# HGRN sample-state decay and the query rotary add moved from the vector engine to GpSimd, with the state update deferred into the next head

A Trainium2 kernel in raw Bass, reviewed for correctness before it was run.

## The reference

~~~python
import jax, jax.numpy as jnp
from jax import lax
import numpy as np
D_MODEL = 1024
BATCH = 1
SEQ = 512
DEPTH = 2
DEC_BATCH = 8
DEC_SEQ = 16
PAST_LEN = 1024
CHUNK = 64
N_META = 16
Q_BLOCK = 128
EPS = 1e-6
MLA_HEADS = 8
QK_NOPE = 64
QK_ROPE = 32
V_HEAD = 64
Q_LORA = 256
KV_LORA = 128
ROPE_THETA = 10000.0
HG_HEADS = 4
HG_DK = 128
HG_DV = 128
D_FF = 2816
CONV_W = 3
MLA_WIDTH = MLA_HEADS * V_HEAD
HG_KW = HG_HEADS * HG_DK
HG_WIDTH = HG_HEADS * HG_DV
MIX_WIDTH = MLA_WIDTH + HG_WIDTH
IN_WIDTH = Q_LORA + KV_LORA + QK_ROPE + 2 * HG_KW + 2 * HG_WIDTH
kernel_name = 'hymba_mla_hgrn2_convglu_stream_step'
def rmsnorm(x, w):
    xf = x.astype(jnp.float32)
    y = xf * lax.rsqrt(jnp.mean(xf * xf, axis=-1, keepdims=True) + EPS)
    return (y * w.astype(jnp.float32)).astype(x.dtype)
def rope(x, pos):
    half = QK_ROPE // 2
    inv = ROPE_THETA ** (-jnp.arange(half, dtype=jnp.float32) / half)
    ang = pos.astype(jnp.float32)[:, None] * inv
    ang = ang.reshape((ang.shape[0],) + (1,) * (x.ndim - 3) + (half,))
    cos, sin = jnp.cos(ang), jnp.sin(ang)
    xf = x.astype(jnp.float32)
    x1, x2 = xf[..., :half], xf[..., half:]
    return jnp.concatenate([x1 * cos - x2 * sin, x1 * sin + x2 * cos], axis=-1).astype(x.dtype)
def split_in(z):
    sizes = (Q_LORA, KV_LORA, QK_ROPE, HG_KW, HG_KW, HG_WIDTH, HG_WIDTH)
    outs, off = [], 0
    for s in sizes:
        outs.append(z[..., off:off + s])
        off += s
    return outs
def mla_core(q_lat, q_pe, kv_lat, k_pe, q_pos, k_pos):
    scale = (QK_NOPE + QK_ROPE) ** -0.5
    s = (jnp.einsum('bthr,bsr->bhts', q_lat, kv_lat)
         + jnp.einsum('bthp,bsp->bhts', q_pe, k_pe)).astype(jnp.float32) * scale
    allowed = (q_pos // CHUNK)[:, None] >= (k_pos // CHUNK)[None, :]
    s = jnp.where(allowed[None, None], s, -jnp.inf)
    p = jax.nn.softmax(s, axis=-1).astype(kv_lat.dtype)
    return jnp.einsum('bhts,bsr->bthr', p, kv_lat)
def mla_prompt(q_lat, q_pe, kv_lat, k_pe, pos):
    L = q_lat.shape[1]
    outs = []
    for start in range(0, L, Q_BLOCK):
        stop = min(start + Q_BLOCK, L)
        last_chunk = (stop - 1 - N_META) // CHUNK
        kmax = min(L, N_META + (last_chunk + 1) * CHUNK)
        outs.append(mla_core(q_lat[:, start:stop], q_pe[:, start:stop], kv_lat[:, :kmax],
                             k_pe[:, :kmax], pos[start:stop], pos[:kmax]))
    return jnp.concatenate(outs, axis=1)
def hgrn_chunk(S, q, gl, k, v):
    C = q.shape[1]
    G = jnp.cumsum(gl, axis=1)
    G_last = G[:, -1]
    o_inter = jnp.einsum('bthk,bhkv->bthv', q * jnp.exp(G), S)
    tri = jnp.tril(jnp.ones((C, C), dtype=bool))
    diff = G[:, :, None] - G[:, None, :]
    decay = jnp.exp(jnp.where(tri[None, :, :, None, None], diff, -jnp.inf))
    A = jnp.einsum('bthk,btshk,bshk->bhts', q, decay, k)
    o = o_inter + jnp.einsum('bhts,bshv->bthv', A, v)
    S_new = jnp.exp(G_last)[..., None] * S + jnp.einsum('bshk,bshv->bhkv', k * jnp.exp(G_last[:, None] - G), v)
    return S_new, o
def hgrn2(hq, hf, hi, hg, lb, gain, S0, is_prompt):
    B, T, _ = hq.shape
    f32 = jnp.float32
    q = jax.nn.silu(hq.astype(f32)).reshape(B, T, HG_HEADS, HG_DK)
    zf = hf.astype(f32).reshape(B, T, HG_HEADS, HG_DK)
    lbh = lb.reshape(HG_HEADS, HG_DK)
    f = lbh + (1.0 - lbh) * jax.nn.sigmoid(zf)
    gl = jnp.log(f)
    k = (1.0 - lbh) * jax.nn.sigmoid(-zf)
    v = hi.astype(f32).reshape(B, T, HG_HEADS, HG_DV)
    S0 = S0.astype(f32)
    if is_prompt:
        n_pad = (-T) % CHUNK
        n_chunks = (T + n_pad) // CHUNK
        def to_chunks(a):
            a = jnp.pad(a, ((0, 0), (n_pad, 0), (0, 0), (0, 0)))
            return a.reshape(B, n_chunks, CHUNK, HG_HEADS, a.shape[-1]).swapaxes(0, 1)
        def step(S, xs):
            return hgrn_chunk(S, *xs)
        S_new, o = lax.scan(step, S0, (to_chunks(q), to_chunks(gl), to_chunks(k), to_chunks(v)))
        o = o.swapaxes(0, 1).reshape(B, n_chunks * CHUNK, HG_HEADS, HG_DV)[:, n_pad:]
    else:
        S_new, o = hgrn_chunk(S0, q, gl, k, v)
    o = rmsnorm(o, gain) * jax.nn.silu(hg.astype(f32).reshape(B, T, HG_HEADS, HG_DV))
    return o.reshape(B, T, HG_WIDTH).astype(hq.dtype), S_new
def token_mixers(h, pos, p, lb, kv_past, pe_past, past_pos, S0, is_prompt):
    B, T, _ = h.shape
    c_q, c_kv, k_pe, hq, hf, hi, hg = split_in(h @ p['w_in'])
    q = (rmsnorm(c_q, p['q_norm']) @ p['w_uq']).reshape(B, T, MLA_HEADS, QK_NOPE + QK_ROPE)
    q_nope = q[..., :QK_NOPE]
    q_pe = rope(q[..., QK_NOPE:], pos)
    kv_lat = rmsnorm(c_kv, p['kv_norm'])
    k_pe = rope(k_pe, pos)
    q_lat = jnp.einsum('bthd,rhd->bthr', q_nope, p['w_uk'])
    if is_prompt:
        o_lat = mla_prompt(q_lat, q_pe, kv_lat, k_pe, pos)
    else:
        o_lat = mla_core(q_lat, q_pe,
                         jnp.concatenate([kv_past.astype(kv_lat.dtype), kv_lat], axis=1),
                         jnp.concatenate([pe_past.astype(k_pe.dtype), k_pe], axis=1),
                         pos, jnp.concatenate([past_pos, pos]))
    o_a = jnp.einsum('bthr,rhd->bthd', o_lat, p['w_uv']).reshape(B, T, MLA_WIDTH)
    o_b, S_new = hgrn2(hq, hf, hi, hg, lb, p['hg_out_norm'], S0, is_prompt)
    y = jnp.concatenate([o_a, o_b], axis=-1) @ p['w_out']
    return y, kv_lat, k_pe, S_new
def conv_ffn(h, p, buf):
    u = h @ p['w_ffn_up']
    a, v = u[..., :D_FF], u[..., D_FF:]
    T = a.shape[1]
    ext = jnp.concatenate([buf.astype(a.dtype), a], axis=1)
    w = p['ffn_conv_w']
    c = p['ffn_conv_b'] + sum(ext[:, j:j + T] * w[j] for j in range(CONV_W))
    out = (jax.nn.silu(c) * v) @ p['w_ffn_down']
    return out, ext[:, -(CONV_W - 1):]
def layer(x, pos, p, lb, kv_past, pe_past, past_pos, S0, conv_buf, is_prompt):
    h = rmsnorm(x, p['norm_mix_pre'])
    mix, kv_lat, k_pe, S_new = token_mixers(h, pos, p, lb, kv_past, pe_past, past_pos, S0, is_prompt)
    x = x + rmsnorm(mix, p['norm_mix_post'])
    h = rmsnorm(x, p['norm_ffn_pre'])
    f, buf = conv_ffn(h, p, conv_buf)
    x = x + rmsnorm(f, p['norm_ffn_post'])
    return x, kv_lat, k_pe, S_new, buf
def setup_inputs(seed: int = 0) -> dict:
    key = jax.random.key(seed)
    ks = jax.random.split(key, 26)
    f32 = jnp.float32
    def nrm(k, shape, scale=1.0):
        return jax.random.normal(k, shape, f32) * scale
    def gain(k, shape):
        return 1.0 + 0.05 * jax.random.normal(k, shape, f32)
    return {
        'x_prompt': nrm(ks[0], (BATCH, SEQ, D_MODEL)),
        'x_sample': nrm(ks[1], (DEC_BATCH, DEC_SEQ, D_MODEL)),
        'cache_kv_latent': nrm(ks[2], (DEPTH, DEC_BATCH, PAST_LEN, KV_LORA)),
        'cache_k_rope': nrm(ks[3], (DEPTH, DEC_BATCH, PAST_LEN, QK_ROPE)),
        'state_hgrn': nrm(ks[4], (DEPTH, DEC_BATCH, HG_HEADS, HG_DK, HG_DV), 0.5),
        'state_ffn_conv': nrm(ks[5], (DEPTH, DEC_BATCH, CONV_W - 1, D_FF)),
        'meta_tokens': nrm(ks[6], (N_META, D_MODEL)),
        'w_in': nrm(ks[7], (DEPTH, D_MODEL, IN_WIDTH), D_MODEL ** -0.5),
        'norm_mix_pre': gain(ks[8], (DEPTH, D_MODEL)),
        'norm_mix_post': gain(ks[9], (DEPTH, D_MODEL)),
        'q_norm': gain(ks[10], (DEPTH, Q_LORA)),
        'kv_norm': gain(ks[11], (DEPTH, KV_LORA)),
        'w_uq': nrm(ks[12], (DEPTH, Q_LORA, MLA_HEADS * (QK_NOPE + QK_ROPE)), Q_LORA ** -0.5),
        'w_uk': nrm(ks[13], (DEPTH, KV_LORA, MLA_HEADS, QK_NOPE), KV_LORA ** -0.5),
        'w_uv': nrm(ks[14], (DEPTH, KV_LORA, MLA_HEADS, V_HEAD), KV_LORA ** -0.5),
        'hg_lower_bounds': 1.0 + 0.1 * jax.random.normal(ks[15], (DEPTH, HG_KW), f32),
        'hg_out_norm': gain(ks[16], (DEPTH, HG_DV)),
        'w_out': nrm(ks[17], (DEPTH, MIX_WIDTH, D_MODEL), MIX_WIDTH ** -0.5),
        'norm_ffn_pre': gain(ks[18], (DEPTH, D_MODEL)),
        'norm_ffn_post': gain(ks[19], (DEPTH, D_MODEL)),
        'w_ffn_up': nrm(ks[20], (DEPTH, D_MODEL, 2 * D_FF), D_MODEL ** -0.5),
        'ffn_conv_w': nrm(ks[21], (DEPTH, CONV_W, D_FF), CONV_W ** -0.5),
        'ffn_conv_b': nrm(ks[22], (DEPTH, D_FF), 0.01),
        'w_ffn_down': nrm(ks[23], (DEPTH, D_FF, D_MODEL), D_FF ** -0.5),
        'final_norm': gain(ks[24], (D_MODEL,)),
    }
def reference(x_prompt, x_sample, cache_kv_latent, cache_k_rope, state_hgrn, state_ffn_conv,
              meta_tokens, w_in, norm_mix_pre, norm_mix_post, q_norm, kv_norm, w_uq, w_uk, w_uv,
              hg_lower_bounds, hg_out_norm, w_out, norm_ffn_pre, norm_ffn_post, w_ffn_up,
              ffn_conv_w, ffn_conv_b, w_ffn_down, final_norm):
    lb_sm = jax.nn.softmax(hg_lower_bounds.astype(jnp.float32), axis=0)
    lb_all = jnp.cumsum(lb_sm, axis=0) - lb_sm[0]
    B = x_prompt.shape[0]
    Bs, Ts = x_sample.shape[0], x_sample.shape[1]
    meta = jnp.broadcast_to(meta_tokens.astype(x_prompt.dtype)[None], (B, N_META, D_MODEL))
    xp = jnp.concatenate([meta, x_prompt], axis=1)
    pos_p = jnp.arange(xp.shape[1], dtype=jnp.int32) - N_META
    past_pos = jnp.arange(cache_kv_latent.shape[2], dtype=jnp.int32)
    pos_s = cache_kv_latent.shape[2] + jnp.arange(Ts, dtype=jnp.int32)
    xs = x_sample
    p_kv, p_pe, p_S, p_buf = [], [], [], []
    s_kv, s_pe, s_S, s_buf = [], [], [], []
    for l in range(DEPTH):
        p = {'w_in': w_in[l], 'norm_mix_pre': norm_mix_pre[l], 'norm_mix_post': norm_mix_post[l],
             'q_norm': q_norm[l], 'kv_norm': kv_norm[l], 'w_uq': w_uq[l], 'w_uk': w_uk[l],
             'w_uv': w_uv[l], 'hg_out_norm': hg_out_norm[l], 'w_out': w_out[l],
             'norm_ffn_pre': norm_ffn_pre[l], 'norm_ffn_post': norm_ffn_post[l],
             'w_ffn_up': w_ffn_up[l], 'ffn_conv_w': ffn_conv_w[l], 'ffn_conv_b': ffn_conv_b[l],
             'w_ffn_down': w_ffn_down[l]}
        S0_p = jnp.zeros((B, HG_HEADS, HG_DK, HG_DV), jnp.float32)
        buf0_p = jnp.zeros((B, CONV_W - 1, D_FF), xp.dtype)
        xp, kv, pe, S, buf = layer(xp, pos_p, p, lb_all[l], None, None, None, S0_p, buf0_p, True)
        p_kv.append(kv); p_pe.append(pe); p_S.append(S); p_buf.append(buf)
        xs, kv, pe, S, buf = layer(xs, pos_s, p, lb_all[l], cache_kv_latent[l], cache_k_rope[l],
                                   past_pos, state_hgrn[l], state_ffn_conv[l], False)
        s_kv.append(kv); s_pe.append(pe); s_S.append(S); s_buf.append(buf)
    y_prompt = rmsnorm(xp[:, N_META:], final_norm)
    y_sample = rmsnorm(xs, final_norm)
    return (y_prompt, y_sample,
            jnp.stack(p_kv), jnp.stack(p_pe), jnp.stack(p_S), jnp.stack(p_buf),
            jnp.stack(s_kv), jnp.stack(s_pe), jnp.stack(s_S), jnp.stack(s_buf))
_drawn_inputs = setup_inputs
def setup_inputs(seed=0):
    import zlib
    import numpy as np
    out = dict(_drawn_inputs(seed))
    spreads = {}
    factors = {'q_norm': 4.356, 'ffn_conv_b': 6.862}
    for name, (base, spread) in spreads.items():
        noise = np.random.default_rng([zlib.crc32(name.encode()), seed]).standard_normal(out[name].shape)
        drawn = base * np.exp(spread * noise) if base else spread * noise
        out[name] = __import__('jax').numpy.asarray(drawn.astype(out[name].dtype))
    for name, factor in factors.items():
        out[name] = (out[name] * factor).astype(out[name].dtype)
    return out
~~~

## The kernel before

This version passed the check below.

Parts that the change does not touch are left out, as marked.

~~~python
from contextlib import ExitStack
import numpy as np
import concourse.bass as bass
from concourse import mybir
F32 = mybir.dt.float32
F32R = mybir.dt.float32r
U8 = mybir.dt.uint8
BF16 = mybir.dt.bfloat16
ALU = mybir.AluOpType
ACT = mybir.ActivationFunctionType
AX_X = mybir.AxisListType.X
P = 128
D = 1024
KD = D // P
DEPTH = 2
META = 16
SEQ = 512
DB, DT = 8, 16
SAMP = DB * DT
PT = META + SEQ
T = PT + SAMP
HALF = T // 2
PAST = 1024
PC = PAST // P
CH = 64
HM, NOPE, ROPE, VH = 8, 64, 32, 64
QL, KL = 256, 128
HG = 4
FF = 2816
KF = FF // P
FH = KF // 2
EPS = 1e-6
SCALE = float(NOPE + ROPE) ** -0.5
BIG = float(2.0 ** 100)
EXT = PT + 2 + DB * (DT + 2)
LEVELS = [64, 32, 16, 8, 4, 2, 1, 0]
W_PIECE = 1024
N_IN, N_UQ, N_OUT, N_UP, N_DOWN = 20, 2, KD, 2 * FH, FH
PIECES = N_IN + N_UQ + N_OUT + 2 * (N_UP + N_DOWN)
P_UQ = N_IN
P_OUT = P_UQ + N_UQ
P_UP = [P_OUT + N_OUT, P_OUT + N_OUT + N_UP + N_DOWN]
P_DOWN = [p + N_UP for p in P_UP]
RAW, SPL = 2, 3
T_HG = 4
T_UQ = T_HG + 4 * HG
T_UK = T_UQ + HM
T_OUT = T_UK + HM // 2
T_UP = [T_OUT + KD, T_OUT + KD + 2 * FH + KD]
T_DOWN = [t + 2 * FH for t in T_UP]
TILES = T_DOWN[1] + KD
C_MIXPRE, C_MIXPOST, C_FFNPRE, C_FFNPOST = 0, 8, 16, 24
C_QN, C_KVN, C_HGN, C_LB0, C_LB1, C_FIN, C_CB, C_CW = 32, 34, 35, 36, 40, 44, 52, 74
NCOL = C_CW + 3 * KF
def build(nc, a):
    ctx = ExitStack()
    sems = {}
    def sb(stack, name, shape, dt=F32):
        return stack.enter_context(nc.sbuf_tensor(name, shape, dt))
    with ctx:
        def S(name):
            if name not in sems:
                sems[name] = ctx.enter_context(nc.semaphore(name))
            return sems[name]
        X = sb(ctx, "X", [P, KD, T])
        Y = sb(ctx, "Y", [P, KD, T])
# ... lines 67 to 74 left out
        reset = sb(ctx, "reset", [P, T], BF16)
        rope = sb(ctx, "rope", [P, T])
        cols = sb(ctx, "cols", [P, DEPTH, NCOL])
        ind = sb(ctx, "ind", [P, DB])
# ... lines 79 to 85 left out
        R = sb(ctx, "R", [P, T])
        R2 = sb(ctx, "R2", [P, T])
        tmp = sb(ctx, "tmp", [P, 2, T])
        mix = ExitStack()
        kvn = sb(mix, "kvn", [P, T])
        kpe = sb(mix, "kpe", [P, T])
        ob = sb(mix, "ob", [P, HG, T])
        wA = sb(mix, "wA", [P, 1024])
        hg = ExitStack()
        cqh = sb(hg, "cqh", [P, 2, T], F32R)
        cql = sb(hg, "cql", [P, 2, T], F32R)
        gate = sb(hg, "gate", [P, 2, T])
        DE = sb(hg, "DE", [P, 2, T])
        Z = sb(hg, "Z", [P, 2, T])
        Am = sb(hg, "Am", [P, 6 * P])
        vtok = sb(hg, "vtok", [P, 6 * P])
        ktok = sb(hg, "ktok", [P, 6 * P])
        st = sb(hg, "st", [P, 5, P])
        S0 = sb(hg, "S0", [P, 2, DB * P])
        hg.close()
        att = ExitStack()
        ckT = sb(att, "ckT", [P, 2, PAST])
        cpe = sb(att, "cpe", [P, 2, PAST])
        pr = ExitStack()
        KT = sb(pr, "KT", [P, HM, PT])
        vt = sb(pr, "vt", [P, 5, HM * VH])
        Pp_ = sb(pr, "Pp", [P, 3, PT])
        Pt = sq
        mx = sb(pr, "mx", [P, 4, 4])
        mxm = sb(pr, "mxm", [META, 3, HM])
        pr.close()
        sa = ExitStack()
        ctok = sb(sa, "ctok", [P, 2, PAST])
        Ps = sb(sa, "Ps", [P, 2, PAST + DT])
        Pts = sb(sa, "Pts", [P, 9 * P])
        OL = sb(sa, "OL", [P, HM, SAMP])
        ms = sb(sa, "ms", [P, 2, 8])
        ql = tmp[:, :, :].rearrange("p a n -> p (a n)")[:, 0:DB * HM * DT]
        ntok = cpe[0:DT, 1, :]
        def qpe(b):
# ... lines 126 to 137 left out
        def pb(name):
            return ctx.enter_context(nc.psum_tensor(name, [P, 1024], F32))
        G = [pb("G0"), pb("G1")]
        WA, WB = pb("WA"), pb("WB")
        def halves(ps, n=HALF, p0=0, p1=P):
            return ps[p0:p1, :].rearrange("p (a n) -> p a n", a=2)[:, :, 0:n]
        def two(ap, n=HALF):
            return ap.rearrange("p (a n) -> p a n", n=n)
        def samples(ap, w=DT):
            return ap.rearrange("p (b t) -> p b t", t=w)
        NORM_SQ = [KD, 2, 1, 1, 1, 1, 1, KD, KD, KD]
        N_NORM = len(NORM_SQ)
        N_MIXPRE, N_CQ, N_CKV, N_HG, N_MIXPOST, N_FFNPRE, N_FFNPOST = 0, 1, 2, 3, 7, 8, 9
# ... lines 151 to 164 left out
        LV = len(LEVELS)
        SPLITS = 2 * KD + 2
        def slot_use(tt):
            return tt // 2 + 1
        def piece_end(g):
# ... lines 170 to 184 left out
        UNITS = [(0, -1)] + [(h, j) for h in range(HM) for j in range(4)]
        NU = len(UNITS)
# ... lines 187 to 201 left out
        N_CONST = 6
# ... lines 203 to 210 left out
        def _(sp):
# ... lines 212 to 215 left out
            for g in range(DEPTH * PIECES):
                if g % PIECES == P_OUT + 5:
                    l = g // PIECES
                    latents(l, 2)
# ... lines 220 to 224 left out
                if g >= RAW:
                    sp.wait_ge(S("w_split"), g - RAW + 1)
                sp.dma_start(wraw[:, g % RAW, :], a["wstream"][g // PIECES, g % PIECES])\
                    .then_inc(S(f"w_in{g % RAW}"), 16)
                if g == 0:
                    for k in range(1, KD, 2):
                        sp.dma_start(X[:, k, :], a["xT"][k]).then_inc(S(f"x_in{k}"), 16)
                if g == 1:
                    for t_, name in ((ones, "ones"), (ident, "ident"), (mask_f, "masks"), (reset_f, "reset"),
                                     (rope, "rope"), (ind, "ind")):
                        sp.dma_start(t_[:, :] if len(t_.shape) == 2 else t_[:, :, :], a[name]).then_inc(S("const"), 16)
        @block.gpsimd
        def _(pool):
            pool.memset(zero[:, :], 0.0).then_inc(S("zero"), 1)
            pool.wait_ge(S("zero"), 1)
            zb = zero[:, 0:1].broadcast_to([P, W_PIECE])
            def residual(r):
                for k in range(KD):
                    pool.wait_ge(S("dx"), r * KD + k + 1)
                    pool.tensor_tensor(X[:, k, :], X[:, k, :], tmp[:, k % 2, :], ALU.add).then_inc(S("x"), 1)
            def split_out(l, heads):
                pool.wait_ge(S("tile"), l * TILES + T_UQ)
                for h in heads:
                    n = l * HG + h
                    pool.wait_ge(S("ob"), n + 1)
                    pool.tensor_tensor(Hh[:, 4 + h, :], ob[:, h, :], zero[:, 0:1].broadcast_to([P, T]), ALU.add)\
                        .then_inc(S("ob_hi"), 1)
                    pool.wait_ge(S("ob_hi"), n + 1)
                    pool.tensor_tensor(Hl[:, 4 + h, :], ob[:, h, :], Hh[:, 4 + h, :], ALU.subtract).then_inc(S("ob_split"), 1)
            def normalize(l):
                for u in range(1, NU):
                    n = unit_keys(UNITS[u][1])
                    pool.wait_ge(S("inv_sum"), l * (NU - 1) + u)
                    pp = Pp(u)[:, 0:n]
                    pool.tensor_tensor(pp, pp, mx[:, u % 4, 2:3].broadcast_to([P, n]), ALU.mult).then_inc(S("probs"), 1)
            for g in range(DEPTH * PIECES):
                l, i = divmod(g, PIECES)
                if i == P_OUT + 1:
                    split_out(l, range(HG - 1))
                if i == P_OUT + 2:
                    split_out(l, [HG - 1])
                if i == P_OUT + 3:
                    pool.wait_ge(S("vt"), 5 * l + 1)
                    pool.wait_ge(S("w_split"), g)
                    for x in range(2):
                        if l or x:
                            pool.wait_ge(S("qpe"), 2 * l + x)
                        pool.tensor_copy((acc, R)[x][64:96, 0:512].rearrange("p (b h t) -> p h b t", h=HM, t=DT),
                                               Y[64:96, :, PT + 64 * x:PT + 64 * x + 64].rearrange("p h (b t) -> p h b t", t=DT))\
                            .then_inc(S("qpe"), 1)
                    pool.wait_ge(S("qpe"), 2 * l + 2)
                    normalize(l)
                if i == P_UP[0] + 2:
                    residual(2 * l)
                if l and i == 2:
                    residual(2 * l - 1)
                pool.wait_ge(S(f"w_in{g % RAW}"), 16 * (g // RAW + 1))
                if g >= SPL:
                    pool.wait_ge(S(piece_end(g - SPL)[0]), piece_end(g - SPL)[1])
                raw, hi, lo = wraw[:, g % RAW, :], whi[:, g % SPL, :], wlo[:, g % SPL, :]
                pool.tensor_tensor(hi, raw, zb, ALU.add).then_inc(S("w_hi"), 1)
                pool.wait_ge(S("w_hi"), g + 1)
                pool.tensor_tensor(lo, raw, hi, ALU.subtract).then_inc(S("w_split"), 1)
            residual(2 * DEPTH - 1)
        @block.tensor
        def _(pe):
# ... lines 291 to 295 left out
            def norm_sum(n, ps):
# ... lines 297 to 299 left out
                for x in range(2):
                    m = mm(ps[:, 512 * x:512 * x + HALF], ones[:, :], acc[:, HALF * x:HALF * x + HALF])
                m.then_inc(S("ssum"), 1)
            def square_sum(n, k):
                c = squares(n) + k
                if k == 0 and n == 0:
                    pe.wait_ge(S("const"), 16 * N_CONST)
                elif k == 0:
                    pe.wait_ge(S("rstd"), n)
                pe.wait_ge(S("sq"), c + 1)
                for x in range(2):
                    m = mm(WA[:, 512 * x:512 * x + HALF], ones[:, :], sq[:, c % 2, HALF * x:HALF * x + HALF],
                           k == 0, k == KD - 1)
                m.then_inc(S("sq_summed"), 1)
            def tile_free(tt):
                if tt >= 2:
                    pe.wait_ge(S(f"evac{tt % 2}"), slot_use(tt) - 1)
            def tile(tt, chunks, rh, rl, ready=None, part=None, after=None):
                lo, hi = part or (0, len(chunks))
                if lo == 0:
                    tile_free(tt)
                for i in range(lo, hi):
                    g, c, k = chunks[i]
                    pe.wait_ge(S("w_split"), g + 1)
                    if ready is not None:
                        ready(k)
# ... lines 326 to 367 left out
            def turns(l, h):
                n = l * HG + h
                tv = l * TILES + T_HG + 4 * h
                pe.wait_ge(S(f"evac{tv % 2}"), slot_use(tv))
                pe.wait_ge(S("A_taken"), (n + 1) * LV)
                to_tokens(WA, hv(h)).then_inc(S("v_turned"), 1)
                pe.wait_ge(S("kG"), n + 1)
                to_tokens(WB, hk(h)).then_inc(S("k_turned"), 1)
            def state_sums(l, h):
                n = l * HG + h
# ... lines 378 to 382 left out
                for x in range(2):
                    e = mm(WB[:, 512 * x:512 * x + 512], ktok[:, 512:512 + P],
                           Z[:, :, :].rearrange("p a n -> p (a n)")[:, 512 * x:512 * x + 512])
                e.then_inc(S("dS_sample"), 1)
            def head_out(l, h):
                n = l * HG + h
# ... lines 389 to 468 left out
            def sample_turn(l, b):
# ... lines 470 to 477 left out
                if b:
                    pe.wait_ge(S("s_Pt"), 3 * (l * DB + b))
                    pe.wait_ge(S("ol_taken"), l * DB + b)
                tr(WB[0:DT, 0:P], Ps[:, b % 2, PAST:PAST + DT]).then_inc(S("s_turned"), 1)
            def sample_out(l, b):
                pe.wait_ge(S("s_Pt"), 3 * (l * DB + b + 1))
# ... lines 484 to 491 left out
            for l in range(DEPTH):
# ... lines 493 to 506 left out
                def queries(h):
                    g = g0 + P_UQ + h // 4
                    tile(t0 + T_UQ + h, [(g, 256 * (h % 4) + k * P, k) for k in range(2)], cqh, cql,
                         lambda k: pe.wait_ge(S("hl"), l * SPLITS + KD + 2))
                for h in range(HG):
                    for lv in range(LV):
                        level(l, h, lv)
                        if lv in (2, 5) and h + 1 < HG:
                            head_tile(l, h + 1, 2 + lv // 5)
                        if lv == 2 and h + 1 == HG:
                            queries(2)
                            queries(3)
# ... lines 519 to 523 left out
                    else:
                        q = 0 if h + 2 == HG else HG
                        queries(q)
                        queries(q + 1)
                    pe.wait_ge(S("s0_new"), l * HG + h + 1)
                    norm_sum(n0 + N_HG + h, WB)
                    if h + 2 < HG:
                        head_tile(l, h + 2, 1)
# ... lines 532 to 536 left out
                    tt = t0 + T_UK + p
                    tile_free(tt)
                    for x in range(2):
                        e = mm(G[tt % 2][:, 512 * x:512 * x + PT // 2], wA[:, P * p:P * p + P],
                               kvn[:, PT // 2 * x:PT // 2 * x + PT // 2])
                    e.then_inc(S("tile"), 1)
                pe.wait_ge(S("ob"), l * HG + HG)
                for i in range(5):
                    cs = slice(META + P * i, META + P * i + P) if i < 4 else slice(0, META)
                    if i == 4:
                        pe.wait_ge(S("vt"), 5 * l + 1)
                    ps = (WA, WA, WB, WB, WA)[i]
                    c = (0, 512, 0, 512, 0)[i]
                    mm(ps[0:P if i < 4 else META, c:c + 512], kvn[:, cs], wA[:, 512:1024]).then_inc(S("values"), 1)
                pe.wait_ge(S("wB_in"), 16 * (l + 1))
                tile_free(t0 + T_OUT + 1)
                for h in range(HM):
                    e = mm(G[1][:, P * h:P * h + P], cpe[0:NOPE, 0, P * h:P * h + P], Y[0:NOPE, h, PT:T])
                e.then_inc(S("ql_ps"), 1)
                pe.wait_ge(S("vt"), 5 * (l + 1))
                for b in range(DB):
                    e = tr(WB[0:DT, P * b:P * b + P], kvn[:, PT + DT * b:PT + DT * b + DT])
                e.then_inc(S("ql_ps"), 1)
                def out_tile(n, part=None):
                    tile(t0 + T_OUT + n, [(g0 + P_OUT + n, k * P, k) for k in (4, 5, 6, 7, 0, 1, 2, 3)], Hh, Hl,
                         lambda k: pe.wait_ge(S("oas_taken"), l + 1) if k < 4 else pe.wait_ge(S("ob_split"), HG * (l + 1)),
                         part)
                pe.wait_ge(S("vt"), 5 * (l + 1))
                pe.wait_ge(S("maskrows"), 32 * (l + 1))
                tile_free(t0 + T_OUT)
                pe.wait_ge(S("ql"), l + 1)
                pe.wait_ge(S("ntok"), l + 1)
                pe.wait_ge(S("qpe"), 2 * (l + 1))
                for u in range(NU + 4):
                    if u < NU:
                        prompt_scores(l, u)
                    if u >= 4:
                        prompt_out(l, u - 4)
                    if 3 <= u < NU + 3:
                        prompt_turn(l, u - 3)
                    if u in (NU, NU + 1):
                        sample_scores(l, u - NU)
                for b in range(DB + 2):
                    if b < DB:
                        if b >= 2:
                            sample_scores(l, b)
                        if b % 2 == 0:
                            new_scores(l, b)
# ... lines 585 to 613 left out
        def _(act):
# ... lines 615 to 633 left out
            def square_x(n, k, src):
# ... lines 635 to 637 left out
                did(f(sq[:, c % 2, :], src, ACT.Square), "sq")
            def rstd(n, ps, width, dst):
                if by_pe(n):
                    act.wait_ge(S("sq_summed"), adder[squares(n + 1) - 1][1])
# ... lines 642 to 648 left out
            def split_x(l, n, c_w, ready):
                for k in range(KD):
                    ready(k)
                    did(f(Hh[:, k, :], X[:, k, :], ACT.Copy, scale=cols[:, l, c_w + k:c_w + k + 1]), "hh")
                    square_x(n, k, X[:, k, :])
            def hi_part(n, dst, src):
                act.wait_ge(S("hf"), n + 1)
                did(f(dst, src, ACT.Copy), "hh")
            def take(tt, dst, src=None, func=ACT.Copy, **kw):
                act.wait_ge(S("tile"), tt + 1)
                return f(dst, halves(G[tt % 2]) if src is None else src, func, **kw)
            def evac(tt, ins):
                did(ins, f"evac{tt % 2}", slot_use(tt))
            for l in range(DEPTH):
# ... lines 663 to 673 left out
                for i in range(2):
                    act.dma_start(S0[:, i, :], a["s0"][l, i]).then_inc(S(f"s0_in{i}"), 16)
                for i, src in enumerate((DE[:, 0, :], DE[:, 1, :], kvn[:, :])):
                    n, k = (n0 + N_CQ, i) if i < 2 else (n0 + N_CKV, 0)
                    act.wait_ge(S(f"evac{(t0 + i) % 2}"), slot_use(t0 + i))
                    square_x(n, k, src)
                rstd(n0 + N_CQ, WA, QL, R2)
# ... lines 681 to 684 left out
                act.dma_start(a["o_kv"][l], kvn[:, :]).then_inc(S("out"), 16)
                act.wait_ge(S("kpe"), l + 1)
                act.dma_start(a["o_kpe"][l], kpe[64:96, :]).then_inc(S("out"), 16)
                def gates(h):
                    n, th = l * HG + h, t0 + T_HG + 4 * h
                    act.wait_ge(S(f"evac{(th + 2) % 2}"), slot_use(th + 2))
                    act.wait_ge(S(f"evac{(th + 3) % 2}"), slot_use(th + 3))
                    if n:
                        act.wait_ge(S("gated"), 2 * n)
# ... lines 694 to 699 left out
                    did(f(hG(h), hG(h), ACT.Ln, scale=lbs[:, l, 1, h:h + 1], bias=lbs[:, l, 0, h:h + 1]), "gl_")
                def q_nope(h):
                    tt = t0 + T_UQ + h
                    act.wait_ge(S("tile"), tt + 1)
                    did(f(two(Y[0:64, h, :]), halves(G[tt % 2], p1=64), ACT.Copy, scale=SCALE), "q_nope")
                gates(0)
                for h in range(HG):
# ... lines 707 to 735 left out
                    rstd(n0 + N_HG + h, WB, P, R2)
                    act.wait_ge(S("s0_new"), n + 1)
                    act.dma_start(a["o_sst"][l, h], S0[:, h % 2, :]).then_inc(S(f"sst_out{h % 2}"), 16)
                    if 1 <= h < HG - 1:
                        act.wait_ge(S(f"sst_out{(h - 1) % 2}"), 16 * (2 * l + (h - 1) // 2 + 1))
                        act.dma_start(S0[:, (h - 1) % 2, :], a["s0"][l, h + 1]).then_inc(S(f"s0_in{(h - 1) % 2}"), 16)
                act.dma_start(Y[96:100, :, :], a["qrows"]).then_inc(S("maskrows"), 16)
                for h in range(HG + 2, HM):
# ... lines 744 to 850 left out
        def _(dve):
# ... lines 852 to 859 left out
            def op(kind):
# ... lines 861 to 863 left out
                return go
            tt_, ts, stt, cp = (op(k) for k in (dve.tensor_tensor, dve.tensor_scalar, dve.scalar_tensor_tensor,
                                                dve.tensor_copy))
            scan, fill, keep, rmax, rsum, recip, mark = (op(k) for k in (
                dve.tensor_tensor_scan, dve.memset, dve.copy_predicated, dve.reduce_max, dve.reduce_sum,
                dve.reciprocal, dve.engine_nop))
            def step(ins):
                did(ins, "dve")
            def evac(tt, ins):
                did(ins, f"evac{tt % 2}", slot_use(tt))
            step(fill(eps[:, :], EPS))
            step(fill(Am[:, :], 0.0))
# ... lines 876 to 878 left out
            def add_square(n, k, first):
                c = squares(n) + k
                dve.wait_ge(S("sq"), c + 1)
                if first:
                    if sums(n):
                        dve.wait_ge(S("ssum"), sums(n))
                    did(cp(acc[:, :], sq[:, c % 2, :]), "sq_added")
                else:
                    did(tt_(acc[:, :], acc[:, :], sq[:, c % 2, :], ALU.add), "sq_added")
            def col(l, c):
                return cols[:, l, c:c + 1]
            def split_cq(l):
                for k in range(2):
                    did(stt(tmp[:, k, :], DE[:, k, :], col(l, C_QN + k), R2[:, :], ALU.mult, ALU.mult), "hf")
                for k in range(2):
                    dve.wait_ge(S("hh"), l * SPLITS + KD + k + 1)
                    did(tt_(cql[:, k, :], tmp[:, k, :], cqh[:, k, :], ALU.subtract), "hl")
            def rest_of_x(l, base, c_w, k):
                dve.wait_ge(S("hh"), base + k + 1)
                did(stt(Hl[:, k, :], X[:, k, :], col(l, c_w + k), Hh[:, k, :], ALU.mult, ALU.subtract), "hl")
            def rotate(tt, dst, scale=1.0):
                ps = G[tt % 2]
                step(stt(two(tmp[64:96, 0, :]), halves(ps, HALF, 96, P), scale, two(rope[96:P, :]), ALU.mult, ALU.mult))
                evac(tt, stt(two(dst), halves(ps, HALF, 64, 96), scale, two(rope[64:96, :]), ALU.mult, ALU.mult))
                dve.wait_ge(S(f"evac{tt % 2}"), slot_use(tt))
                return tt_(dst, dst, tmp[64:96, 0, :], ALU.add)
            def residual(l, n, c_w, r, then):
                dve.wait_ge(S("rstd"), n + 1)
                for k in range(KD + 2):
                    if k < KD:
                        if k >= 2:
                            dve.wait_ge(S("x"), r * KD + k - 1)
                        did(stt(tmp[:, k % 2, :], Y[:, k, :], col(l, c_w + k), R[:, :], ALU.mult, ALU.mult), "dx")
                    if k >= 2 and then:
                        then(k - 2)
                did(mark(), "R_used")
            def scaled(tt, dst):
                dve.wait_ge(S("tile"), tt + 1)
                evac(tt, tt_(two(dst), halves(G[tt % 2]), two(R[:, :]), ALU.mult))
            def hg_diff(l, h, lv):
                n, m, G_, d = l * HG + h, LEVELS[lv], hG(h), DE[:, lv % 2, :]
                g1, g2, ref = sub_halves(G_, m)
                d1, d2, _ = sub_halves(d, m)
                step(tt_(d1, ref, g1, ALU.subtract))
                did(tt_(d2, g2, ref, ALU.subtract), "D")
            def hg_decayed(l, h, lv):
                n, m = l * HG + h, LEVELS[lv]
                dve.wait_ge(S("E"), n * (LV + 1) + lv + 1)
                e1, e2, _ = sub_halves(DE[:, lv % 2, :], m)
                z1, z2, _ = sub_halves(Z[:, lv % 2, :], m)
                k1, _, _ = sub_halves(hk(h), m)
# ... lines 930 to 932 left out
            def hg_take(l, h, lv):
# ... lines 934 to 936 left out
                if m <= 8:
                    step(keep(Am[:, 512:640], mk, WB[:, bank:bank + P]))
                    step(keep(Am[0:META, 640:640 + META], mk[0:META, 0:META],
                                             WB[0:META, bank + P:bank + P + META]))
                did(keep(Am[:, 0:512].rearrange("p (j t) -> p j t", j=4),
                                    mk.rearrange("p (a t) -> p a t", a=1).broadcast_to([P, 4, P]),
                                    WA[:, bank:bank + 512].rearrange("p (j t) -> p j t", j=4)), "A_taken")
            for l in range(DEPTH):
                t0, n0 = l * TILES, l * N_NORM
                if l == 0:
                    for k in range(KD):
                        rest_of_x(l, 0, C_MIXPRE, k)
                if l == 0:
                    dve.wait_ge(S("const"), 16 * N_CONST)
                    step(cp(reset[:, :], reset_f))
                    step(cp(masks[:, :, :].rearrange("p (a b) t -> p a (b t)", a=2), mask_f))
                    dve.wait_ge(S("lb_sig"), 2)
                    step(fill(lbs[:, 0, 0, :], 0.0))
                    step(fill(lbs[:, 0, 1, :], 1.0))
                step(fill(Am[:, :], 0.0))
                dve.wait_ge(S("rstd"), n0 + N_MIXPRE + 1)
                for i, dst in enumerate((DE[:, 0, :], DE[:, 1, :], kvn[:, :])):
                    scaled(t0 + i, dst)
                add_square(n0 + N_CQ, 0, True)
                add_square(n0 + N_CQ, 1, False)
                dve.wait_ge(S("tile"), t0 + 4)
                step(rotate(t0 + 3, kpe[64:96, :]))
                did(tt_(kpe[64:96, :], kpe[64:96, :], R[64:96, :], ALU.mult), "kpe")
                scaled(t0 + T_HG, hv(0))
                dve.wait_ge(S("rstd"), n0 + N_CQ + 1)
                split_cq(l)
                did(mark(), "R2_used")
                add_square(n0 + N_CKV, 0, True)
                scaled(t0 + T_HG + 1, hk(0))
                scaled(t0 + T_HG + 2, hq(0))
                dve.wait_ge(S("rstd"), n0 + N_CKV + 1)
                did(stt(kvn[:, :], kvn[:, :], col(l, C_KVN), R2[:, :], ALU.mult, ALU.mult), "kvn")
                did(mark(), "R2_used")
                scaled(t0 + T_HG + 3, gate[:, 0, :])
                def gated(h):
                    n = l * HG + h
                    dve.wait_ge(S("sig"), 3 * (n + 1))
                    step(ts(hk(h), hk(h), lbs[:, l, 1, h:h + 1], None, ALU.mult))
                    did(tt_(hq(h), hq(h), tmp[:, 0, :], ALU.mult), "gated")
                    did(tt_(gate[:, h % 2, :], gate[:, h % 2, :], tmp[:, 1, :], ALU.mult), "gated")
                    dve.wait_ge(S("gl_"), n + 1)
                    step(scan(hG(h), reset[:, :], hG(h), 0.0, ALU.mult, ALU.add))
                def queries(h):
                    dve.wait_ge(S("q_nope"), l * HM + h + 1)
                    step(rotate(t0 + T_UQ + h, Y[64:96, h, :], SCALE))
                def finish(h):
                    dve.wait_ge(S("rstd"), n0 + N_HG + h + 1)
                    did(tt_(ob[:, h, :], ob[:, h, :], R2[:, :], ALU.mult), "ob")
                    did(mark(), "R2_used")
                gated(0)
                for h in range(HG):
                    n, th = l * HG + h, t0 + T_HG + 4 * (h + 1)
                    for i in range(LV + 2):
                        if i < LV - 1:
                            hg_diff(l, h, i)
                        if 1 <= i < LV:
                            hg_decayed(l, h, i - 1)
                        if i == LV - 1:
                            G_, d = hG(h), DE[:, 0, :]
                            step(tt_(d[:, 0:META], G_[:, META - 1:META].broadcast_to([P, META]), G_[:, 0:META],
                                     ALU.subtract))
                            for lo, hi_, w in ((META, PT, P), (PT, T, DT)):
                                g3 = G_[:, lo:hi_].rearrange("p (b t) -> p b t", t=w)
                                e = tt_(d[:, lo:hi_].rearrange("p (b t) -> p b t", t=w),
                                        g3[:, :, w - 1:w].broadcast_to([P, (hi_ - lo) // w, w]), g3, ALU.subtract)
                                did(e, "dve" if lo == META else "D")
                        if i in (1, 3, 5, 8) and h + 1 < HG:
                            x = (1, 3, 5, 8).index(i)
                            scaled(th + x, (hv(h + 1), hk(h + 1), hq(h + 1), gate[:, (h + 1) % 2, :])[x])
                        elif i in (1, 3, 5):
                            queries(i // 2)
                            if i == 5:
                                queries(3)
                        if i == 3 and h:
                            finish(h - 1)
                        if i >= 2:
                            hg_take(l, h, i - 2)
                    dve.wait_ge(S("E"), n * (LV + 1) + LV + 1)
                    did(tt_(hk(h), hk(h), DE[:, 0, :], ALU.mult), "kG")
                    did(tt_(hq(h), hq(h), DE[:, 1, :], ALU.mult), "qG")
                    dve.wait_ge(S("tok"), 2 * n + 1)
                    did(tt_(Z[:, :, :].rearrange("p a n -> p (a n)")[:, 0:DB * P].rearrange("p (b v) -> p b v", b=DB),
                            vtok[:, 512:640].rearrange("p (a v) -> p a v", a=1).broadcast_to([P, DB, P]),
                            ind[:, :].rearrange("p (b a) -> p b a", a=1).broadcast_to([P, DB, P]), ALU.mult), "v_apart")
                    if h + 2 == HG:
                        did(mark(), "R_used")
                    dve.wait_ge(S("dS"), n + 1)
                    if n:
                        dve.wait_ge(S("pst_out"), 16 * n)
                    did(cp(st[:, 0, :], WA[:, 512:640]), "state")
                    for j in range(4):
                        dve.wait_ge(S("state"), 5 * n + j + 1)
                        e_ = META + P * (j + 1) - 1
                        did(stt(st[:, j + 1, :], st[:, j, :], DE[:, 1, e_:e_ + 1], WA[:, P * j:P * j + P], ALU.mult, ALU.add), "state")
                    if h + 1 < HG:
                        gated(h + 1)
                    c = squares(n0 + N_HG + h)
                    dve.wait_ge(S("o"), n + 1)
                    dve.wait_ge(S("sq"), c + 1)
                    gt = gate[:, h % 2, :]
                    s3 = S0[:, h % 2, :].rearrange("p (b v) -> p b v", b=DB)
                    for (p0, p1), (a0, a1) in (((0, 512), (META, PT)), ((512, 512 + META), (0, META))):
                        step(stt(ob[:, h, a0:a1], WA[:, p0:p1], col(l, C_HGN), gt[:, a0:a1], ALU.mult, ALU.mult))
                    step(stt(ob[:, h, PT:T], WA[:, 640:640 + SAMP], col(l, C_HGN), gt[:, PT:T], ALU.mult, ALU.mult))
                    step(tt_(s3, s3, DE[:, 1, PT:T].rearrange("p (b t) -> p b t", t=DT)[:, :, DT - 1:DT]
                             .broadcast_to([P, DB, P]), ALU.mult))
                    dve.wait_ge(S("dS_sample"), n + 1)
                    did(tt_(S0[:, h % 2, :], S0[:, h % 2, :], WB[:, :], ALU.add), "s0_new")
                    c = squares(n0 + N_HG + h)
                    dve.wait_ge(S("sq"), c + 1)
                    dve.wait_ge(S("ssum"), sums(n0 + N_HG + h))
                    did(mark(), "o_taken")
                    did(cp(acc[:, :], sq[:, c % 2, :]), "sq_added")
                queries(HG)
                queries(HG + 1)
                finish(HG - 1)
                for h in range(HG + 2, HM):
                    queries(h)
                dve.wait_ge(S("sst_out0"), 16 * 2 * (l + 1))
                dve.wait_ge(S("sst_out1"), 16 * 2 * (l + 1))
                dve.wait_ge(S("pst_out"), 16 * HG * (l + 1))
                step(cp(KT[64:96, :, :], kpe[64:96, 0:PT].rearrange("p (a n) -> p a n", a=1).broadcast_to([32, HM, PT])))
                for i in range(5):
                    dve.wait_ge(S("values"), 5 * l + i + 1)
                    ps = (WA, WA, WB, WB, WA)[i]
                    c = (0, 512, 0, 512, 0)[i]
                    np_ = P if i < 4 else META
                    did(cp(vt[0:np_, i, :], ps[0:np_, c:c + 512]), "vt")
                dve.wait_ge(S("ql_ps"), 2 * l + 1)
                did(cp(ql.rearrange("p (b h t) -> p h b t", h=HM, t=DT),
                       G[1][:, :].rearrange("p (h b t) -> p h b t", h=HM, t=DT)), "ql")
                for u in range(NU + 4):
                    if u < NU:
# ... lines 1075 to 1077 left out
                        if j < 0:
                            s3 = ps[0:META, 0:P].rearrange("p (h k) -> p h k", h=HM)
                            p3 = Pp(0)[0:META, 0:P].rearrange("p (h k) -> p h k", h=HM)
                            step(rmax(mxm[:, 0, :], s3, AX_X))
                            did(tt_(p3, s3, mxm[:, 0, :].rearrange("p (h a) -> p h a", a=1)
                                    .broadcast_to([META, HM, META]), ALU.subtract), "max")
                        else:
                            did(rmax(mx[:, u % 4, 0:1], ps[:, 0:unit_keys(j)], AX_X, negate=True), "max")
                    if 1 <= u < NU + 1:
                        v = u - 1
                        dve.wait_ge(S("exp"), l * NU + v + 1)
                        if v == 0:
                            step(rsum(mxm[:, 1, :], p3, AX_X))
                            step(recip(mxm[:, 2, :], mxm[:, 1, :]))
                            did(tt_(p3, p3, mxm[:, 2, :].rearrange("p (h a) -> p h a", a=1)
                                    .broadcast_to([META, HM, META]), ALU.mult), "probs_meta")
                        else:
                            did(recip(mx[:, v % 4, 2:3], mx[:, v % 4, 1:2]), "inv_sum")
# ... lines 1096 to 1137 left out
                for n in range(KD):
                    add_square(n0 + N_MIXPOST, n, n == 0)
                dve.wait_ge(S(f"evac{(t0 + T_OUT + KD - 1) % 2}"), slot_use(t0 + T_OUT + KD - 1))
                residual(l, n0 + N_MIXPOST, C_MIXPOST, 2 * l,
                         lambda k: rest_of_x(l, l * SPLITS + KD + 2, C_FFNPRE, k))
# ... lines 1143 to 1199 left out
def layouts(x):
# ... lines 1201 to 1250 left out
    pos = np.concatenate([np.arange(PT) - META, PAST + np.tile(np.arange(DT), DB)]).astype(f)
# ... lines 1252 to 1272 left out
CONV = 3
OUTS = {
# ... lines 1275 to 1277 left out
def kernel(**inputs):
# ... lines 1279 to 1282 left out
    aps = {n[3:]: nc.dram_tensor(n, v.shape, mybir.dt.from_np(v.dtype), kind="ExternalInput").ap() for n, v in arrays.items()}
    for n, shape in OUTS.items():
        aps[n] = nc.dram_tensor(n, shape, F32, kind="ExternalOutput").ap()
# ... lines 1286 to 1300 left out
~~~

## The change

The change takes two elementwise jobs off the busy vector engine. The sample-state decay and the last add of each query's rotary embedding now run on GpSimd, between weight-piece splits. A small `dec` tile carries the per-sample decay, so GpSimd does not hold up reuse of `DE`. The rotary scratch alternates between the two `tmp` slots, and the state add is deferred behind the next head's first difference. New semaphores `dec`, `s0_decayed` and `rotated` tie the engines together.

~~~diff
--- before.py
+++ after.py
@@ -101,8 +101,9 @@
         vtok = sb(hg, "vtok", [P, 6 * P])
         ktok = sb(hg, "ktok", [P, 6 * P])
         st = sb(hg, "st", [P, 5, P])
         S0 = sb(hg, "S0", [P, 2, DB * P])
+        dec = sb(hg, "dec", [P, DB])
         hg.close()
         att = ExitStack()
         ckT = sb(att, "ckT", [P, 2, PAST])
         cpe = sb(att, "cpe", [P, 2, PAST])
@@ -241,8 +242,29 @@
             def residual(r):
                 for k in range(KD):
                     pool.wait_ge(S("dx"), r * KD + k + 1)
                     pool.tensor_tensor(X[:, k, :], X[:, k, :], tmp[:, k % 2, :], ALU.add).then_inc(S("x"), 1)
+            def decay_state(l, h):
+                n = l * HG + h
+                pool.wait_ge(S("dec"), n + 1)
+                pool.wait_ge(S("o"), n + 1)
+                s3 = S0[:, h % 2, :].rearrange("p (b v) -> p b v", b=DB)
+                pool.tensor_tensor(s3, s3, dec[:, :].rearrange("p (b a) -> p b a", a=1).broadcast_to([P, DB, P]),
+                                   ALU.mult).then_inc(S("s0_decayed"), 1)
+            def add_rotated(l, heads, g):
+                pool.wait_ge(S("w_split"), g)
+                if heads[0]:
+                    pool.wait_ge(S("s0_decayed"), (l + 1) * HG)
+                    if heads[0] > HG:
+                        pool.wait_ge(S("ob_split"), (l + 1) * HG)
+                else:
+                    pool.wait_ge(S("s0_decayed"), (l + 1) * HG - 1)
+                for h in heads:
+                    tt = l * TILES + T_UQ + h
+                    pool.wait_ge(S(f"evac{tt % 2}"), slot_use(tt))
+                    pool.tensor_tensor(Y[64:96, h, :], Y[64:96, h, :], tmp[64:96, h % 2, :], ALU.add)\
+                        .then_inc(S("rotated"), 1)
+                    pool.wait_ge(S("rotated"), l * HM + h + 1)
             def split_out(l, heads):
                 pool.wait_ge(S("tile"), l * TILES + T_UQ)
                 for h in heads:
                     n = l * HG + h
@@ -258,12 +280,19 @@
                     pp = Pp(u)[:, 0:n]
                     pool.tensor_tensor(pp, pp, mx[:, u % 4, 2:3].broadcast_to([P, n]), ALU.mult).then_inc(S("probs"), 1)
             for g in range(DEPTH * PIECES):
                 l, i = divmod(g, PIECES)
+                for h in range(HG):
+                    if i == (T_HG + 11, T_HG + 15, P_UQ + 1, P_OUT + 2)[h]:
+                        decay_state(l, h)
+                if i == P_OUT:
+                    add_rotated(l, range(HG), g)
                 if i == P_OUT + 1:
                     split_out(l, range(HG - 1))
                 if i == P_OUT + 2:
+                    add_rotated(l, (HG, HG + 1), g)
                     split_out(l, [HG - 1])
+                    add_rotated(l, (HG + 2, HG + 3), g)
                 if i == P_OUT + 3:
                     pool.wait_ge(S("vt"), 5 * l + 1)
                     pool.wait_ge(S("w_split"), g)
                     for x in range(2):
@@ -548,8 +577,9 @@
                     ps = (WA, WA, WB, WB, WA)[i]
                     c = (0, 512, 0, 512, 0)[i]
                     mm(ps[0:P if i < 4 else META, c:c + 512], kvn[:, cs], wA[:, 512:1024]).then_inc(S("values"), 1)
                 pe.wait_ge(S("wB_in"), 16 * (l + 1))
+                pe.wait_ge(S("q_nope"), HM * (l + 1))
                 tile_free(t0 + T_OUT + 1)
                 for h in range(HM):
                     e = mm(G[1][:, P * h:P * h + P], cpe[0:NOPE, 0, P * h:P * h + P], Y[0:NOPE, h, PT:T])
                 e.then_inc(S("ql_ps"), 1)
@@ -565,8 +595,9 @@
                 pe.wait_ge(S("maskrows"), 32 * (l + 1))
                 tile_free(t0 + T_OUT)
                 pe.wait_ge(S("ql"), l + 1)
                 pe.wait_ge(S("ntok"), l + 1)
+                pe.wait_ge(S("rotated"), HM * (l + 1))
                 pe.wait_ge(S("qpe"), 2 * (l + 1))
                 for u in range(NU + 4):
                     if u < NU:
                         prompt_scores(l, u)
@@ -895,14 +926,12 @@
                     did(tt_(cql[:, k, :], tmp[:, k, :], cqh[:, k, :], ALU.subtract), "hl")
             def rest_of_x(l, base, c_w, k):
                 dve.wait_ge(S("hh"), base + k + 1)
                 did(stt(Hl[:, k, :], X[:, k, :], col(l, c_w + k), Hh[:, k, :], ALU.mult, ALU.subtract), "hl")
-            def rotate(tt, dst, scale=1.0):
+            def rotate(tt, dst, scale=1.0, slot=0):
                 ps = G[tt % 2]
-                step(stt(two(tmp[64:96, 0, :]), halves(ps, HALF, 96, P), scale, two(rope[96:P, :]), ALU.mult, ALU.mult))
+                step(stt(two(tmp[64:96, slot, :]), halves(ps, HALF, 96, P), scale, two(rope[96:P, :]), ALU.mult, ALU.mult))
                 evac(tt, stt(two(dst), halves(ps, HALF, 64, 96), scale, two(rope[64:96, :]), ALU.mult, ALU.mult))
-                dve.wait_ge(S(f"evac{tt % 2}"), slot_use(tt))
-                return tt_(dst, dst, tmp[64:96, 0, :], ALU.add)
             def residual(l, n, c_w, r, then):
                 dve.wait_ge(S("rstd"), n + 1)
                 for k in range(KD + 2):
                     if k < KD:
@@ -959,9 +988,10 @@
                     scaled(t0 + i, dst)
                 add_square(n0 + N_CQ, 0, True)
                 add_square(n0 + N_CQ, 1, False)
                 dve.wait_ge(S("tile"), t0 + 4)
-                step(rotate(t0 + 3, kpe[64:96, :]))
+                rotate(t0 + 3, kpe[64:96, :])
+                step(tt_(kpe[64:96, :], kpe[64:96, :], tmp[64:96, 0, :], ALU.add))
                 did(tt_(kpe[64:96, :], kpe[64:96, :], R[64:96, :], ALU.mult), "kpe")
                 scaled(t0 + T_HG, hv(0))
                 dve.wait_ge(S("rstd"), n0 + N_CQ + 1)
                 split_cq(l)
@@ -982,9 +1012,16 @@
                     dve.wait_ge(S("gl_"), n + 1)
                     step(scan(hG(h), reset[:, :], hG(h), 0.0, ALU.mult, ALU.add))
                 def queries(h):
                     dve.wait_ge(S("q_nope"), l * HM + h + 1)
-                    step(rotate(t0 + T_UQ + h, Y[64:96, h, :], SCALE))
+                    if h >= 2:
+                        dve.wait_ge(S("rotated"), l * HM + h - 1)
+                    rotate(t0 + T_UQ + h, Y[64:96, h, :], SCALE, h % 2)
+                def new_state(h):
+                    n = l * HG + h
+                    dve.wait_ge(S("s0_decayed"), n + 1)
+                    dve.wait_ge(S("dS_sample"), n + 1)
+                    did(tt_(S0[:, h % 2, :], S0[:, h % 2, :], WB[:, :], ALU.add), "s0_new")
                 def finish(h):
                     dve.wait_ge(S("rstd"), n0 + N_HG + h + 1)
                     did(tt_(ob[:, h, :], ob[:, h, :], R2[:, :], ALU.mult), "ob")
                     did(mark(), "R2_used")
@@ -993,8 +1030,10 @@
                     n, th = l * HG + h, t0 + T_HG + 4 * (h + 1)
                     for i in range(LV + 2):
                         if i < LV - 1:
                             hg_diff(l, h, i)
+                        if i == 0 and h:
+                            new_state(h - 1)
                         if 1 <= i < LV:
                             hg_decayed(l, h, i - 1)
                         if i == LV - 1:
                             G_, d = hG(h), DE[:, 0, :]
@@ -1038,21 +1077,20 @@
                     c = squares(n0 + N_HG + h)
                     dve.wait_ge(S("o"), n + 1)
                     dve.wait_ge(S("sq"), c + 1)
                     gt = gate[:, h % 2, :]
-                    s3 = S0[:, h % 2, :].rearrange("p (b v) -> p b v", b=DB)
                     for (p0, p1), (a0, a1) in (((0, 512), (META, PT)), ((512, 512 + META), (0, META))):
                         step(stt(ob[:, h, a0:a1], WA[:, p0:p1], col(l, C_HGN), gt[:, a0:a1], ALU.mult, ALU.mult))
                     step(stt(ob[:, h, PT:T], WA[:, 640:640 + SAMP], col(l, C_HGN), gt[:, PT:T], ALU.mult, ALU.mult))
-                    step(tt_(s3, s3, DE[:, 1, PT:T].rearrange("p (b t) -> p b t", t=DT)[:, :, DT - 1:DT]
-                             .broadcast_to([P, DB, P]), ALU.mult))
-                    dve.wait_ge(S("dS_sample"), n + 1)
-                    did(tt_(S0[:, h % 2, :], S0[:, h % 2, :], WB[:, :], ALU.add), "s0_new")
+                    if n:
+                        dve.wait_ge(S("s0_decayed"), n)
+                    did(cp(dec[:, :].rearrange("p (b a) -> p b a", a=1), samples(DE[:, 1, PT:T])[:, :, DT - 1:DT]), "dec")
                     c = squares(n0 + N_HG + h)
                     dve.wait_ge(S("sq"), c + 1)
                     dve.wait_ge(S("ssum"), sums(n0 + N_HG + h))
                     did(mark(), "o_taken")
                     did(cp(acc[:, :], sq[:, c % 2, :]), "sq_added")
+                new_state(HG - 1)
                 queries(HG)
                 queries(HG + 1)
                 finish(HG - 1)
                 for h in range(HG + 2, HM):
~~~

## The check

The check is the build for the chip, then a run in the instruction-level simulator with its race detector on. The run must end, and the outputs must be finite and agree with the reference within bounds. The ways it can end:

A. it passes
B. a data race: two accesses to the same memory (SBUF, PSUM or DRAM) that nothing orders, a PSUM bank conflict among them
C. a semaphore race: a wait that different increments can meet, or an increment or clear that is not ordered with a wait and can change what the wait sees
D. deadlock or hang: instructions wait on each other for ever, whether the build finds the cycle, the simulator stops, or the run times out
E. NaN or inf turns up in an output or on the way
F. wrong values: finite, but they differ from the reference by more than the check allows
G. a read of memory that was never written or still holds another tile's data, or an access out of bounds
H. the build refuses the kernel: no space, an operand or instruction that the hardware rules do not allow, or a check of the builder such as low-precision accumulation
I. the chip stops the program with an error

## The review, before the run

**S0 and dec.** GpSimd's decay waits `dec` n+1 and `o` n+1. `o` follows the PE read of S0, and through PE the S0 load. DVE's `new_state` waits `s0_decayed` n+1 and `dS_sample` n+1. ACT's store waits `s0_new`. DVE rewrites `dec` only after `s0_decayed` n. All of this is ordered.

**dec placement.** By the listed sizes, hg grows from 46208 to 46240 bytes, below att plus pr at about 50000. `dec` lands under `Pp` slot 1, which is first written long after DVE has seen the last `s0_decayed`. Safe.

**WB.** PE still waits `s0_new` before `norm_sum(..., WB)`, so deferring the read of WB exposes nothing. `sq_added` now precedes `s0_new`, but PE waits on `s0_new` explicitly.

**Deadlock, by piece number.**
- Decays sit before pieces 15, 19, 21 and 24.
- Reaching piece 15 needs tile 11 consumed, which PE issues at level 5 of head 0. Reaching piece 19 needs tile 15, at level 5 of head 1. Reaching piece 21 needs tile 17, after `norm_sum(1)`.
- Before `s0_new(h)`, PE needs no piece that is held behind `decay_state(h)`. Queries 0 to 3 use piece 20, split before the third decay.
- `new_state(h)` follows only `hg_diff(h+1, 0)`, which waits on no PE result.
- `add_rotated(0..3)` at piece 22 needs evacuations that DVE makes at i=1, 3 and 5 of head 3. Queries 2 and 3 need `rotated` 1 and 2, which come in that order. Queries 4 to 7 need 3 to 6. No cycle found.

**Semaphore counts.** `rotated` rises 8 per layer and `s0_decayed` and `dec` rise 4 per layer, each from one engine. GpSimd's evac waits use `slot_use(tt)`, and those increments stay ordered by PE's tile reuse.

**Key rotation on DVE.** The explicit evac wait is gone before the add into `kpe`. Other code, such as back-to-back `add_square` into `acc`, implies that `op` waits for the previous `did`. `evac` passes its count to `did`, so this looks covered.

**Y.** GpSimd writes partitions 64–96. PE's early `ql_ps` reads partitions 0–64 behind the new `q_nope` wait. The score matmuls wait `rotated` 8(l+1). Safe.

**Shapes and numerics.** `dec` is [P,8,1] on both sides of its copy, then broadcast to [P,8,128]. The arithmetic is the same fp32 multiply and add. Safe.

**tmp: least trust.** `rotate` leaves its product in `tmp[64:96, h % 2, :]`, and GpSimd reads it later. DVE's `rotated` wait protects reuse only two heads ahead. Head 7 waits for count 6, so the reads for heads 6 and 7 (counts 7 and 8) are never awaited by DVE.

The next writer of that storage is the `ql` copy. `ql` is `tmp[...]` flattened, columns 0 to 1024 on all 128 partitions. That covers slot 0 and 368 columns of slot 1, partitions 64–96 included. Before the change DVE did the add itself, so its own waits protected the storage.

After query 7, DVE waits `sst_out0/1`, `pst_out`, `values` and `ql_ps`:
- `sst_out1` proves the fourth decay, but in GpSimd order the last two rotations come after that decay.
- `values` rests on PE work and `ob`, which is a DVE count.
- Before `ql_ps`, PE waits `wB_in`, `q_nope` and a tile slot. Its `rotated` wait comes only after it has waited for `ql`, so it cannot protect that write.

One path could close the gap. If the `wB` load is issued by SP at or after piece `P_OUT + 5`, SP has already seen piece 24 split, and that split follows both rotations on GpSimd. The issuing line is not shown. ACT could equally issue it after its last `q_nope`, and then nothing orders GpSimd's reads of `tmp` before DVE's write of `ql`. A `dve.wait_ge(S("rotated"), HM * (l + 1))` before that copy is what is missing.

Chances: A 40%, B 48%, C 2%, D 4%, E 1%, F 2%, G 1%, H 1%, I 1%.

Forecast: B

## The result

The version failed with a data race.

~~~text
RaceCondition: Single-core race (core 0)
WRITE(tmp) without proper synchronization with prior op READ(tmp) which is Pool instruction #73, but this WRITE is only synchronized with Pool instructions through #70.
Prior Instruction I-681 :  PL TensorTensor wait:S[evac0]>=14 out=[dt.float32@Y_set+339808:[[5248, 32], [1, 656]]] in=[dt.float32@Y_set+339808:[[5248, 32], [1, 656]], dt.float32@tmp_set+83968:[[1312, 32], [1, 656]]] op=AluOpType.add  update:S[rotated]++1
Current Instruction I-18846 : DVE TensorCopy wait:S[vt]>=5 out=[dt.float32@tmp_set:[[1312, 128], [16, 8], [128, 8], [1, 16]]] in=[dt.float32@G1_set:[[1024, 128], [1, 1024]]]  update:S[ql]++1
~~~

## The repair

A later version passed the same check. Against the failing version:

~~~diff
--- before.py
+++ after.py
@@ -1100,18 +1100,19 @@
                 dve.wait_ge(S("pst_out"), 16 * HG * (l + 1))
                 step(cp(KT[64:96, :, :], kpe[64:96, 0:PT].rearrange("p (a n) -> p a n", a=1).broadcast_to([32, HM, PT])))
                 for i in range(5):
                     dve.wait_ge(S("values"), 5 * l + i + 1)
                     ps = (WA, WA, WB, WB, WA)[i]
                     c = (0, 512, 0, 512, 0)[i]
                     np_ = P if i < 4 else META
                     did(cp(vt[0:np_, i, :], ps[0:np_, c:c + 512]), "vt")
                 dve.wait_ge(S("ql_ps"), 2 * l + 1)
+                dve.wait_ge(S("rotated"), HM * (l + 1))
                 did(cp(ql.rearrange("p (b h t) -> p h b t", h=HM, t=DT),
                        G[1][:, :].rearrange("p (h b t) -> p h b t", h=HM, t=DT)), "ql")
                 for u in range(NU + 4):
                     if u < NU:
                         j = UNITS[u][1]
                         ps = (WA, G[0])[u % 2]
                         dve.wait_ge(S("scores"), l * NU + u + 1)
                         if j < 0:
                             s3 = ps[0:META, 0:P].rearrange("p (h k) -> p h k", h=HM)
~~~

## Why

**The fault.** The change moved the last rotary add of each query from DVE to GpSimd. Before, `rotate` ended with `return tt_(dst, dst, tmp[64:96, 0, :], ALU.add)` on DVE, so the read of `tmp` and DVE's later overwrite of `tmp` were both DVE work. Now DVE leaves a product in `tmp[64:96, slot, :]` and GpSimd reads it in `add_rotated`. A later DVE write to that storage therefore needs a wait that leads back to GpSimd's read, directly or through another engine.

The change gives such a wait only inside `queries`: `dve.wait_ge(S("rotated"), l * HM + h - 1)`, which guards reuse of a slot two heads later. In layer 0 the last one is at head 7 and asks for 6. The adds for heads 6 and 7 raise `rotated` to 7 and 8, and DVE waits for neither.

The next write to this storage is the `ql` copy. `ql` is `tmp` flattened, columns 0 to 1023 of 1312, on all 128 partitions. It covers all of slot 0 and 368 of the 656 columns of slot 1.

**The message.**
- In the Pool instruction, `Y_set+339808` is 64·5248 + 6·656, so it is partition 64, head 6. `tmp_set+83968` is 64·1312, so it is partition 64, slot 0.
- `evac0>=14` agrees: in layer 0 the tile is 20 + 6 = 26, and 26 // 2 + 1 = 14.
- The writer has `update:S[ql]++1`. Its `vt>=5` waits on DVE's own copies and says nothing of GpSimd.
- DVE is synchronised with Pool "only … through #70", and the read is #73. Between the adds of heads 5 and 6 stand, waits not counted, only the two `tensor_tensor` of `split_out(l, [HG - 1])`. The add of head 6 is thus three after that of head 5, which fits #70 being head 5, the sixth `rotated`.

The other waits before the copy do not help. `sst_out1` implies the fourth `decay_state`, but GpSimd runs that before the adds of heads 4 to 7. `values` rests on PE and on `ob`, which is DVE's count. The `ql_ps` wait leads to PE, whose `pe.wait_ge(S("rotated"), HM * (l + 1))` stands after its `pe.wait_ge(S("ql"), l + 1)`, too late to protect the copy. The message also shows that no left-out line supplies another path for this write.

**The repair.** Its one line, `dve.wait_ge(S("rotated"), HM * (l + 1))`, stands directly before the copy. `rotated` rises by eight per layer, all from GpSimd, and GpSimd waits for each increment before its next add. Reaching 8(l+1) means all eight reads of `tmp` have ended. This orders the writer after the last reader in both layers, so it cures the race.

It closes no cycle. In code order, what the adds of heads 6 and 7 wait for from DVE stands before the new wait: their `evac` comes from `queries`, and `ob_split` needs the `ob` of `finish(HG - 1)`. Neither needs `ql`. The later version passed the check.

**Not settled.** The add of head 7 reads slot 1, whose first 368 columns the copy also overwrites. By the code it had the same gap, but the message names only head 6. The run also does not show whether the write would actually have overtaken the read.

## On a chip

It could do harm: DVE could overwrite the product before GpSimd adds it, and head 6 or 7 would get wrong rotary query values and so wrong attention scores, with nothing in the code to catch it. The Trainium skill's architecture page says that engines run in parallel, synchronise only through semaphores, and that unsynchronised access to the same memory is a real hazard. How often the timing would go wrong is not shown.

## The review in hindsight

The review named the cause and chose B. The step that decided it was a comparison of counts over the last heads: "Head 7 waits for count 6, so the reads for heads 6 and 7 (counts 7 and 8) are never awaited by DVE." It then looked for the next writer of that storage, found `ql` through its definition as a view of `tmp`, listed the waits before the copy, and argued from `sst_out1`, `values` and `ql_ps` that they do not cover the reads. It saw that PE's `rotated` wait comes after PE's wait for `ql`. The wait it called missing is the line of the repair.

It left one path open, through the `wB` load, because the issuing line is left out. It still gave A 40%. The message closes that path: DVE had seen Pool only through #70. No real flaw shows in the steps that led to the forecast.

## What to carry to other kernels

When one operation moves to another engine, its reads move too, and every later overwrite of its inputs by the engine it left must now be ordered after those reads through semaphores, directly or by way of another engine. A wait that guards slot reuse two trips ahead leaves the last two trips unguarded, so compare the final count awaited with the final count raised. Then find the next writer of the storage under any name, views included, and check that the reader's final count reaches that writer's engine before the write.
